# Transformer trunk: pooled and top-k attention, gated delta rule, two feed-forward sublayers

A Trainium2 kernel in Tile, and a series of changes to it. Each change is traced through the code, then its result is given.

`Trunk.run` goes through four sublayers, even, feed-forward, odd and feed-forward, and gives each its input as `h`, eight "h4" tiles holding high and low parts. Every large product is three float32r matmuls (`mm3`) into a PSUM bank of tag "main", "chain" or "side", with weights loaded by DMA and split by ScalarE and either VectorE or GpSimd. Smaller chains such as `attend`, `pooled`, `k_chain` and `side` are Python generators kept in `self.gens`; each `self.pump()` advances every one by its rate, which fixes where their instructions stand in the code order between projections. Tiles of one tag share the number of slots that `BUFS` or a `bufs` argument gives, and Tile orders the engines from the reads and writes of each tile. `self.after` and `self.behind` add explicit order edges, and the odd sublayer's projection loop runs under `manual_schedule`.

## The inputs

The reference program's inputs, by name, type and shape:

~~~text
x: float32 [1, 512, 1024]
c: float32 [1, 1024]
e_mod_w: float32 [1, 1024, 3072]
e_mod_b: float32 [1, 3072]
e_w_in: float32 [1, 1024, 1476]
e_pool_w: float32 [1, 4, 128, 128]
e_pool_scale: float32 [1, 512]
e_kv_norm: float32 [1, 128]
e_w_uk: float32 [1, 8, 128, 64]
e_w_uv: float32 [1, 8, 128, 64]
e_w_out: float32 [1, 1024, 1024]
e_ln_g: float32 [1, 1024]
e_ln_b: float32 [1, 1024]
o_mod_w: float32 [1, 1024, 3072]
o_mod_b: float32 [1, 3072]
o_w_in: float32 [1, 1024, 4112]
o_conv_w: float32 [1, 4, 3072]
o_a_log: float32 [1, 8]
o_dt_bias: float32 [1, 8]
o_out_norm: float32 [1, 128]
o_w_out: float32 [1, 1024, 1024]
o_ln_g: float32 [1, 1024]
o_ln_b: float32 [1, 1024]
f_mod_w: float32 [2, 1024, 3072]
f_mod_b: float32 [2, 3072]
f_w_up: float32 [2, 1024, 5376]
f_conv_w: float32 [2, 3, 5376]
f_conv_b: float32 [2, 5376]
f_w_down: float32 [2, 2688, 1024]
f_ln_g: float32 [2, 1024]
f_ln_b: float32 [2, 1024]
~~~

## The kernel

This version passes the check below. Parts that the changes do not touch are left out, as marked.

~~~python
import math
from contextlib import ExitStack
import concourse.bass as bass
import concourse.tile as tile
from concourse import bass_utils, mybir
from concourse.masks import make_identity, make_lower_triangular, make_upper_triangular
from concourse._compat import with_exitstack
F32 = mybir.dt.float32
F32R = mybir.dt.float32r
AF = mybir.ActivationFunctionType
ALU = mybir.AluOpType
P = 128
S = 512
D = 1024
NB = S // P
KC = D // P
DFF = 2688
NF = DFF // P
ALPHA = 4.0 ** 0.25
LN_EPS = 1e-5
RMS_EPS = 1e-6
class Trunk:
    def __init__(self, ctx, tc, a, out, subs):
        self.tc, self.nc, self.a, self.out, self.subs = tc, tc.nc, a, out, subs
        pool = lambda name, **k: ctx.enter_context(tc.tile_pool(name=name, **k))
# ... lines 26 to 38 left out
        self.gate_d = self.dram.tile([1, D], F32, name="gate_d")
    def nm(self, s):
        self.uid += 1
        return f"{s}_{self.uid}"
    def after(self, inst, prev):
        self.tc.add_manual_dep(inst.ins, prev.ins.name, mybir.DependencyInfo(mybir.DependencyClass.NoSync, mybir.DependencyReason.DATA), reason="order")
    def behind(self, inst, prev):
        self.tc.add_manual_dep(inst.ins, prev.ins.name, mybir.DependencyInfo(mybir.DependencyClass.Sync, mybir.DependencyReason.DATA), reason="order")
    def go(self, gen, rate=1):
        item = [gen, rate]
        self.gens.append(item)
        return item
    def pump(self, n=1):
        for _ in range(n):
            for item in list(self.gens):
                for _ in range(item[1]):
                    if next(item[0], self) is self:
                        self.gens.remove(item)
                        break
    def drain(self):
        while self.gens:
            self.pump()
    BUFS = {"wr": 3, "wh": 5, "wl": 5, "h4": 8, "g4": 14, "t": 5, "c": 5, "x": 4, "xn": 2, "gate": 1, "mr": 2, "acc": 1}
    def b(self, tag, shape, dt=F32):
        return self.big.tile(shape, dt, tag=tag, name=self.nm(tag), bufs=self.BUFS[tag])
    def s(self, shape, tag, dt=F32, bufs=2):
        return self.sm.tile(shape, dt, tag=tag, name=self.nm(tag), bufs=bufs)
    def ps(self, tag="chain"):
        return self.psum.tile([P, 512], F32, tag=tag, name=self.nm(tag), bufs={"main": 4, "chain": 3, "side": 1}[tag])
    def split(self, src, shape, htag, ltag, lo_eng=None):
        nc = self.nc
        hi, lo = self.b(htag, shape, F32R), self.b(ltag, shape, F32R)
        nc.scalar.activation(hi, src, AF.Copy)
        (lo_eng or nc.vector).tensor_tensor(lo, src, hi.bitcast(F32), op=ALU.subtract)
        return hi, lo
    def mm3(self, ps, l, r, start, stop):
        mm = self.nc.tensor.matmul
        inst = mm(ps, l[0], r[0], start=start, stop=False)
        mm(ps, l[0], r[1], start=False, stop=False)
        mm(ps, l[1], r[0], start=False, stop=stop)
        return inst
    def raw_w(self, src, c0, n=P):
        raw = self.b("wr", [P, KC, n])
        self.nc.sync.dma_start(raw, src[:, c0:c0 + n].rearrange("(k p) n -> p k n", p=P))
        return raw
    def load_w(self, src, c0, n=P, lo_eng=None, tags=("wh", "wl")):
        return self.split(self.raw_w(src, c0, n), [P, KC, n], *tags, lo_eng)
    def load_rows(self, src, r0, tags=("wh", "wl"), lo_eng=None):
        raw = self.b("wr", [P, D])
        self.nc.sync.dma_start(raw, src[r0:r0 + P, :])
        return self.split(raw, [P, D], *tags, lo_eng)
    FIRST = 5
    ORDER = [(t[0], int(t[1])) for t in ("g0 g1 g2 g3 g4 k0 k1 k2 k3 k4 k5 k6 k7 q0 q1 q2 q3 g5 "
                                         "q4 q5 q6 q7 v0 v1 v2 v3 v4 v5 v6 v7 g6 g7").split()]
    QUIET = [("q", 4), ("q", 5), ("q", 6), ("q", 7)]
    YS = [("v", 0), ("v", 2), ("v", 4), ("v", 6)]
    def tiles(self, kind):
        if kind == "f":
            return [(n * P, P) for f in range(NF) for n in (f, NF + f)]
        if kind == "o":
            col = {"g": 3 * D, "k": D, "q": 0, "v": 2 * D}
            return [(4 * D, 16)] + [(col[k] + n * P, P) for k, n in self.ORDER]
        return [(1152, P), (1280, P), (1408, 68), (1024, P)] + [(512 + j * P, P) for j in range(4)] + [(j * P, P) for j in (3, 2, 1, 0)]
    def prefetch(self, i, lo_eng=None):
        self.pre = []
        if i < len(self.subs):
            kind, l = self.subs[i]
            src = self.a[{"e": "e_w_in", "o": "o_w_in", "f": "f_w_up"}[kind]][l]
            self.pre = [self.load_w(src, *t, lo_eng) for t in self.tiles(kind)[:self.FIRST]]
    TURN = {0: 2, 2: 3}
    def proj(self, ps, w, h, cols=slice(0, S), ks=range(KC)):
        for k in ks:
            inst = self.mm3(ps[:, cols], [t[:, k, :] for t in w], [t[k // 2][:, k % 2, cols] for t in h], k == 0, k == KC - 1)
        return inst
    def projs(self, src, tiles, h, start=None, lo_eng=None):
        nc = self.nc
        first = self.FIRST if start is None else 4
        ws, pss = [], []
        if start is None:
            ws = self.pre
            pss = [self.ps("main" if n < 4 else "side") for n in range(first)]
            for n, (t, w, p) in enumerate(zip(tiles, ws, pss)):
                inst = self.proj(p[:t[1]], w, h, slice(0, S // 2))
                if n in self.TURN:
                    self.after(self.turns[self.TURN[n]], inst)
            self.turns = {}
        else:
            done = [0] * first
            made = 0
            next(start)
            for b, nk in enumerate(self.BLOCKS):
                made += nk
                for t in tiles[len(ws):min(first, len(ws) + 2)]:
                    ws.append(self.load_w(src, *t, nc.gpsimd))
                    pss.append(self.ps("main" if len(pss) < 4 else "side"))
                todo = list(enumerate(zip(tiles, ws, pss)))
                late = b == len(self.BLOCKS) - 2
                if late:
                    next(start)
                for n, (t, w, p) in todo:
                    self.proj(p[:t[1]], w, h, ks=range(done[n], made))
                    done[n] = made
                if not late and b + 1 < len(self.BLOCKS):
                    next(start)
        AHEAD, ROOM = 2, int(self.kind == "o")
        eng = lambda n: lo_eng[n] if isinstance(lo_eng, list) else lo_eng
        ahead = [self.load_w(src, *t, eng(first + n)) for n, t in enumerate(tiles[first:first + AHEAD])]
        raws = [self.raw_w(src, *t) for t in tiles[first + AHEAD:first + AHEAD + ROOM]]
        for t, w, p in zip(tiles, ws, pss):
            if start is None:
                self.proj(p[:t[1]], w, h, slice(S // 2, S))
            yield p[:t[1]]
        for n in range(first, len(tiles)):
            m = tiles[n][1]
            p = self.ps("main")
            self.proj(p[:m], ahead.pop(0), h)
            if n + AHEAD + ROOM < len(tiles):
                raws.append(self.raw_w(src, *tiles[n + AHEAD + ROOM]))
            if raws:
                raw = raws.pop(0)
                ahead.append(self.split(raw, list(raw.shape), "wh", "wl", eng(n + AHEAD)))
            yield p[:m]
    def load_x(self, tb, t, c):
        self.nc.sync.dma_start(t, self.a["x"][0, tb * P:(tb + 1) * P, c])
        return t
    def columns(self, parts, name):
        nc = self.nc
        st = self.s([P, P], "stage")
        inst = nc.gpsimd.memset(st, 0.0)
        if self.started is not None:
            self.after(inst, self.started)
# ... lines 170 to 175 left out
        o = self.const.tile([P, r], F32, name=name)
        nc.vector.tensor_copy(o[:, :r], p[:, :r])
        return o
    def setup(self):
        nc, a, c = self.nc, self.a, self.const
        self.xs = [self.b("x", [P, D]) for _ in range(NB)]
        self.ident = c.tile([P, P], F32, name="ident")
        make_identity(nc, self.ident)
        self.junk = c.tile([P, P], F32, name="junk")
        nc.vector.memset(self.junk, 1.0)
        self.ones = c.tile([P, P], F32R, name="ones")
        nc.vector.tensor_copy(self.ones, self.junk)
        self.mhalf = c.tile([P, 32], F32, name="mhalf")
# ... lines 189 to 194 left out
    def params(self):
        a = self.a
        parts = []
        for i, (kind, l) in enumerate(self.subs):
            parts.append((a[kind + "_mod_b"][l, 0:2 * D].rearrange("(r p) -> r p", p=P), 16))
            parts.append((a[kind + "_ln_g"][l].rearrange("(r p) -> r p", p=P), 8))
            parts.append((a[kind + "_ln_b"][l].rearrange("(r p) -> r p", p=P), 8))
        self.pc = self.columns(parts, "pc")
# ... lines 203 to 233 left out
    def mod_cols(self, i, j, parts=None):
        nc = self.nc
        if parts is None:
            parts = yield from self.mod_acc(i, j)
            yield
        o = self.s([P, KC], f"modc{j}")
        for q in range(2):
            self.sum_rows(parts[q], o[:, 4 * q:4 * q + 4])
            yield
        nc.vector.tensor_tensor(o, o, self.pc[:, 32 * i + 8 * j:32 * i + 8 * j + 8], op=ALU.add)
        return o
    def sum_rows(self, acc, out, tag="side"):
        n = out.shape[1]
        p = self.ps(tag)
        for k in range(n):
            self.nc.tensor.transpose(p[:, k * P:(k + 1) * P], acc[:, k * P:(k + 1) * P], self.ident)
        self.nc.vector.tensor_reduce(out, p[:, :n * P].rearrange("p (k n) -> p k n", n=P), op=ALU.add, axis=mybir.AxisListType.X)
    def mod_gb(self, i, sums=(None, None)):
# ... lines 252 to 254 left out
        G = self.s([P, KC], "G")
        nc.vector.tensor_scalar(G, sc, 1.0, None, op0=ALU.add)
        B = sh
        if i > 0:
            c0 = 32 * (i - 1) + 16
            B = self.s([P, KC], "B")
# ... lines 261 to 289 left out
    def before_o(self, i):
        return i + 1 < len(self.subs) and self.subs[i + 1][0] == "o"
    def sums(self, i):
        sc = yield from self.mod_acc(i, 1, "t")
        sh = yield from self.mod_acc(i, 0, "t", "c")
        self.ahead = (sh, sc)
    def side(self, i):
        nxt = i + 1 if i + 1 < len(self.subs) else None
        if self.subs[i][0] == "o":
            if nxt is not None:
                yield from self.mod_gb(nxt, self.ahead)
            yield from self.affine(i)
            self.gate = self.b("gate", [P, D])
            self.nc.sync.dma_start(self.gate, self.gate_d.partition_broadcast(P))
            return
        yield from self.affine(i)
        yield from self.mod_gate(i)
        if i == 0:
            self.params()
        if nxt is not None:
            yield from self.mod_gb(nxt)
        if self.before_o(i):
            yield from self.mod_gate(nxt, True)
    def new_h(self):
        return ([self.b("h4", [P, 2, S], F32R) for _ in range(4)], [self.b("h4", [P, 2, S], F32R) for _ in range(4)])
    def make_h(self, tb, xn, h):
        nc = self.nc
        G, B = self.GB
# ... lines 318 to 335 left out
    BLOCKS = (2, 2, 1, 1, 1, 1)
# ... lines 337 to 427 left out
    def load_ln(self, i, *tags):
        kind, l = self.subs[i]
        self.lng, self.lnb = (self.b(t, [P, D]) for t in tags)
        for t, n in ((self.lng, "_ln_g"), (self.lnb, "_ln_b")):
            self.nc.sync.dma_start(t, self.a[kind + n][l:l + 1, :].partition_broadcast(P))
    def affine(self, i):
        if i > 0:
            self.load_ln(i - 1, "gate", "acc")
            for n, x in enumerate(self.xs):
                inst = self.nc.gpsimd.tensor_tensor(x, x, self.lng, op=ALU.mult)
                if n == 0:
                    self.behind(inst, self.hold or self.made)
                yield
                self.nc.gpsimd.tensor_tensor(x, x, self.lnb, op=ALU.add)
                yield
    def ffn(self, i, l, h):
# ... lines 444 to 469 left out
        LAST = 5
        def mms(tb, q, f, w, g):
            return self.mm3(pss[tb][q], [t[:, f % 2, tb * P:(tb + 1) * P] for t in g],
                            [t[:, q * 512:(q + 1) * 512] for t in w], f == 0, f == NF - 1)
# ... lines 474 to 476 left out
        for j in range(len(gs)):
# ... lines 478 to 480 left out
            for f in range(2 * j, 2 * j + n):
                w = self.load_rows(a["f_w_down"][l], f * P, ("wh", "wl") if f <= NF - LAST else ("g4", "g4"))
                if f < NF - LAST:
                    for tb in range(NB):
                        for q in range(2):
                            mms(tb, q, f, w, g)
                    self.pump()
                else:
                    late.append((f, w, g))
# ... lines 490 to 501 left out
    def run(self):
        self.setup()
        h = self.new_h()
        for i, (kind, l) in enumerate(self.subs):
            self.begin = self.start(h) if i == 0 else None
            self.kind = kind
            self.mod_off_dve = kind != "f"
            self.hold = None
            h = {"e": self.even, "o": self.odd, "f": self.ffn}[kind](i, l, h)
    def out_proj(self, i, wsrc, lhs):
        kept = self.BUFS["wh"]
        pss = {}
        def mms(tb, q, f, start, stop):
            return self.mm3(pss[tb][q], lhs(tb, f), [t[:, q * 512:(q + 1) * 512] for t in w[f]], start, stop)
# ... lines 516 to 527 left out
        for f in again:
            w[f] = self.load_rows(wsrc, f * P, ("g4", "g4"), self.nc.gpsimd)
        turned = []
        for tb in (0, 1):
# ... lines 532 to 534 left out
        for tb in (2, 3):
            pss[tb] = [self.ps("main") for _ in range(2)]
            for q in range(2):
                for n, f in enumerate(order):
                    inst = mms(tb, q, f, f == order[0], f == order[-1])
                    if (tb, q, n) in ((2, 1, 4), (3, 0, 6)):
                        self.after(inst, turned[tb - 2])
            if tb == 3:
                self.prefetch(i + 1, self.nc.gpsimd)
            self.epilogue(i, tb, pss[tb], hn)
            turned.append(self.turned)
    def out_proj2(self, i, wsrc, lhs, xs=None):
        pss = [[] for _ in range(NB)]
        def load(q, g, *tags):
            raw = self.b("wr", [P, 2, 512])
            self.nc.sync.dma_start(raw, wsrc[2 * g * P:(2 * g + 2) * P, q * 512:(q + 1) * 512].rearrange("(k p) n -> p k n", p=P))
            return self.split(raw, [P, 2, 512], *tags)
        def mms(tb, q, f, w):
            return self.mm3(pss[tb][q], lhs(tb, f), [t[:, f % 2, :] for t in w[f // 2]], f == 0, f == KC - 1)
        w = [load(0, g, "wh", "wl") for g in range(2)]
        for tb in range(NB):
            pss[tb].append(self.ps("main"))
            for f in range(KC):
                mms(tb, 0, f, w)
                if tb == 0 and f in (1, 3):
                    w.append(load(0, len(w), "wh", "wl"))
                if f == KC - 1:
                    self.residual(tb, 0, pss[tb][0], xs and xs(tb))
                yield
        hn = self.hn = self.new_h() if i + 1 < len(self.subs) else None
        w = [load(1, 0, "wh", "wl")] + [load(1, g, "g4", "g4") for g in range(1, 4)]
        turned = []
        for tb in range(NB):
            pss[tb].append(self.ps(("chain", "side", "main", "main")[tb]))
            for f in range(KC):
                inst = mms(tb, 1, f, w)
                if tb > 1 and f == 4:
                    self.after(inst, turned[tb - 2])
            if tb == NB - 1:
                self.prefetch(i + 1, self.nc.gpsimd)
            self.epilogue(i, tb, (None, pss[tb][1]), hn)
            turned.append(self.turned)
    def even(self, i, l, h):
        nc, a = self.nc, self.a
        mm, tr = nc.tensor.matmul, nc.tensor.transpose
        NEG = -1e30
        PAD = 16
        kvn = self.s([P, P], "kvn", bufs=1)
        nc.sync.dma_start(kvn, a["e_kv_norm"][l:l + 1, :].partition_broadcast(P))
        psc = self.columns([(a["e_pool_scale"][l].rearrange("(g p) -> g p", p=P), 4)], "psc")
        inv = self.s([P, 16], "inv", bufs=1)
        for t in range(15):
            nc.gpsimd.memset(inv[:, t:t + 1], 1.0 / (t + 1))
        mb0 = self.s([P, P], "mb0", bufs=1)
        nc.gpsimd.memset(mb0, 0.0)
        nc.gpsimd.memset(mb0[:64, 64:], NEG)
        out = self.projs(a["e_w_in"][l], self.tiles("e"), h, self.begin, nc.gpsimd)
        qi = self.b("g4", [P, 2, S])
        for j in range(2):
# ... lines 594 to 598 left out
        wr = self.b("t", [P, S])
        nc.scalar.activation(wr[64:68, :], p[64:68], AF.Copy, scale=1.0 / 16)
        wi = self.s([P, 16], "wi", bufs=1)
        mb12 = self.b("g4", [P, 5, P])
        mb = [mb0, mb12[:, :2, :].rearrange("p c n -> p (c n)"), mb12[:, 2:, :].rearrange("p c n -> p (c n)"), self.b("c", [P, S])]
        def topk():
            for tb in range(1, NB):
                acc = mb[tb]
                for r in range(16):
                    m8 = self.s([P, 8], "m8")
                    nc.vector.max(m8, acc)
                    nc.vector.match_replace(acc, m8, acc, -3e38)
                    if r % 8 == 7:
                        yield
                nc.vector.tensor_scalar(acc, acc, -2e38, NEG, op0=ALU.is_gt, op1=ALU.mult)
        def scores():
            p = self.ps()
            for tb in range(NB):
                tr(p[:, 4 * tb:4 * tb + 4], wr[64:68, tb * P:(tb + 1) * P], self.ident[64:68, 64:68])
            nc.vector.tensor_copy(wi, p[:, :16])
            for tb in range(1, NB):
                n = (tb + 1) * P
                acc = mb[tb]
                for ih in (0, 2, 1, 3):
                    b0 = (ih % 2) * 64
                    p = self.ps("main")
                    mm(p[:, :n], qi[b0:b0 + 64, ih // 2, tb * P:(tb + 1) * P], ki[b0:b0 + 64, :n], start=True, stop=True)
                    r = self.b("c", [P, S])
                    nc.scalar.activation(r[:, :n], p[:, :n], AF.Relu)
                    s = wi[:, 4 * tb + ih:4 * tb + ih + 1]
                    if ih == 0:
                        nc.vector.tensor_scalar(acc, r[:, :n], s, None, op0=ALU.mult)
                    else:
                        nc.vector.scalar_tensor_tensor(acc, r[:, :n], s, acc, op0=ALU.mult, op1=ALU.add)
                nc.vector.memset(acc[:64, n - 64:n], NEG)
                if tb == 1:
                    self.go(topk())
                yield
        ck = self.b("g4", [P, 2, S])
        ckn, cknT = ck[:, 0, :].rearrange("p (j r) -> p j r", r=P), ck[:, 1, :]
        ct = self.b("t", [P, S])
        nc.scalar.activation(ct, next(out), AF.Copy)
        def latent():
# ... lines 642 to 646 left out
            for tb in range(NB):
                c = slice(tb * P, (tb + 1) * P)
                nc.scalar.activation(self.junk, p[:, c], AF.Square, accum_out=ss[:, tb:tb + 1])
            nc.vector.tensor_scalar(ss, ss, 1.0 / P, RMS_EPS, op0=ALU.mult, op1=ALU.add)
            nc.gpsimd.tensor_tensor(ss, ss, self.mhalf[:, :NB], op=ALU.pow)
            for tb in range(NB):
                nc.vector.scalar_tensor_tensor(ckn[:, tb, :], p[:, tb * P:(tb + 1) * P], ss[:, tb:tb + 1], kvn, op0=ALU.mult, op1=ALU.mult)
# ... lines 654 to 665 left out
        def keys():
            for j in range(4):
                p = self.ps()
                mm(p, wk[:, 2 * j:2 * j + 2, :], cknT, start=True, stop=True)
                nc.scalar.activation(kT[j // 2][:, j % 2, :], p, AF.Copy)
                yield
            for tb in range(NB):
                p = self.ps()
                mm(p, cknT[:, tb * P:(tb + 1) * P], wv, start=True, stop=True)
                nc.scalar.activation(vs[tb // 2][:, tb % 2, :], p, AF.Copy)
                yield
        self.go(scores())
        self.go(latent())
        self.go(self.side(i), 2)
        kT, vs = ([self.b("x", [P, 2, S]) for _ in range(2)] for _ in range(2))
        for j in range(4):
            if j == 1:
                self.go(keys(), 2)
            nc.scalar.activation(qT[j // 2][:, j % 2, :], next(out), AF.Copy)
            self.pump()
        yh = [self.b("g4", [P, 2, S], F32R) for _ in range(4)]
        yl = [self.b("g4", [P, 2, S], F32R) for _ in range(4)]
        TT = ("main", "chain", "chain", "chain")
        LT = ("main", "main", "chain", "chain")
        def attend(tb, j, gap):
            n = (tb + 1) * P
            cols = slice(tb * P, n)
            both = 2 * n <= S
            lgs = self.b("h4", [P, 2, n])
            ps = [self.ps(LT[tb])[:, :n] for _ in range(2)]
            for e in range(2):
                r = slice(64 * e, 64 * e + 64)
                mm(ps[e], qT[j // 2][r, j % 2, cols], kT[j // 2][r, j % 2, :n], start=True, stop=True)
            for e in range(2):
                lg = lgs[:, e, :]
                mx = self.s([P, 2], "mx", bufs=12)
                nc.vector.tensor_tensor_reduce(lg, ps[e], mb[tb], -0.125, 3e38, op0=ALU.add, op1=ALU.min, accum_out=mx[:, 0:1])
                nc.scalar.activation(lg, lg, AF.Exp, bias=mx[:, 0:1], scale=-1.0, accum_out=mx[:, 1:2])
                nc.vector.reciprocal(mx[:, 1:2], mx[:, 1:2])
                nc.gpsimd.tensor_scalar(lg, lg, mx[:, 1:2], 1.0, op0=ALU.mult, op1=ALU.mult)
            for _ in range(gap):
                yield
            pT = self.b("h4", [P, tb + 1, 2, P])
            ps = [self.ps(TT[tb]) for _ in range(1 if both else 2)]
            for e in range(2):
                for c in range(tb + 1):
                    c0 = c * P + (e * n if both else 0)
                    tr(ps[0 if both else e][:, c0:c0 + P], lgs[:, e, c * P:(c + 1) * P], self.ident)
            if both:
                nc.scalar.activation(pT, ps[0][:, :2 * n].rearrange("p (e c t) -> p c e t", e=2, t=P), AF.Copy)
            else:
                for e in range(2):
                    nc.scalar.activation(pT[:, :, e, :], ps[e][:, :n].rearrange("p (c t) -> p c t", t=P), AF.Copy)
            yield
            p = self.ps()[:, :P]
            for e in range(2):
                hd = 2 * j + e
                for c in range(tb + 1):
                    mm(p[64 * e:64 * e + 64, :], vs[c // 2][:, c % 2, hd * 64:(hd + 1) * 64], pT[:, c, e, :], start=c == 0, stop=c == tb)
            hi, lo = yh[2 + j // 2][:, j % 2, cols], yl[2 + j // 2][:, j % 2, cols]
            nc.scalar.activation(hi, p, AF.Copy)
            nc.vector.tensor_tensor(lo, p, hi.bitcast(F32), op=ALU.subtract)
        def pooled(gi, p):
            u = self.b("g4", [P, PAD + S])
            nc.gpsimd.memset(u[:, :PAD], 0.0)
            nc.scalar.activation(u[:, PAD:], p, AF.Copy)
            src = u
            for st in range(gi + 1):
                lag = 1 << st
                dst = self.b("g4", [P, PAD + S])
                nc.gpsimd.memset(dst[:, :lag], 0.0)
                nc.gpsimd.tensor_tensor(dst[:, lag:], src[:, lag:], src[:, :PAD + S - lag], op=ALU.add)
                src = dst
            w = 2 << gi
            m = self.b("t", [P, S])
            nc.vector.scalar_tensor_tensor(m, src[:, PAD:], 1.0 / w, u[:, PAD:], op0=ALU.mult, op1=ALU.subtract)
            nc.vector.tensor_tensor(m[:, :w - 1], src[:, PAD:PAD + w - 1], inv[:, :w - 1], op=ALU.mult)
            nc.vector.tensor_tensor(m[:, :w - 1], m[:, :w - 1], u[:, PAD:PAD + w - 1], op=ALU.subtract)
            for _ in range(3):
                yield
            p = self.ps()
            mm(p, wp[:, gi, :], m, start=True, stop=True)
            hi, lo = yh[gi // 2][:, gi % 2, :], yl[gi // 2][:, gi % 2, :]
            nc.scalar.activation(hi, p, AF.Copy, scale=psc[:, gi:gi + 1])
            nc.vector.scalar_tensor_tensor(lo, p, psc[:, gi:gi + 1], hi.bitcast(F32), op0=ALU.mult, op1=ALU.subtract)
        for j, gi in enumerate((3, 2, 1, 0)):
            self.go(pooled(gi, next(out)))
            self.pump()
            if j > 0:
                self.go(attend(0, j - 1, 2))
        self.go(attend(0, 3, 2))
        for j in range(4):
            self.go(attend(1, j, 2))
            self.pump()
        first = self.out_proj2(i, a["e_w_out"][l], lambda tb, f: [t[f // 2][:, f % 2, tb * P:(tb + 1) * P] for t in (yh, yl)],
                               lambda tb: self.load_x(tb, self.b("t", [P, 512]), slice(0, 512)))
        for n in range(8):
            self.go(attend(2 + n // 4, n % 4, 2))
            self.pump()
            for _ in range(2):
                next(first)
        for n in range(4):
            self.pump()
            for _ in range(2):
                next(first)
        self.drain()
        self.xs = [self.b("x", [P, D]) for _ in range(NB)]
        for tb, x in enumerate(self.xs):
            c = slice(512, D)
            self.load_x(tb, x[:, c], c)
        for _ in first:
            pass
        return self.hn
    def odd(self, i, l, h):
        nc, a = self.nc, self.a
        win = a["o_w_in"][l]
        H = 8
        mm, tr = nc.tensor.matmul, nc.tensor.transpose
        def k1(name, n=P):
            return self.s([P, n], name, bufs=1)
        def bc(ap, n):
            return ap.unsqueeze(2).to_broadcast([P, ap.shape[1], n])
        def over(ap, m):
            return ap.unsqueeze(1).to_broadcast([P, m, ap.shape[1]])
# ... lines 790 to 796 left out
        NH = NB * H
# ... lines 798 to 807 left out
        dram = lambda name, shape: self.dram.tile(shape, F32, name=name)
# ... lines 809 to 812 left out
        def gate(hd, p):
            gt = self.b("t", [P, S])
            inst = nc.scalar.activation(gt, p, AF.Silu)
            if self.exp is not None:
                self.after(inst, self.exp)
            nc.sync.dma_start(og_d[hd], gt)
            return inst
        def scalars(ba, silu):
            p = self.ps()
            for tb in range(NB):
# ... lines 823 to 827 left out
            bz, az, be, ae = z[:, :NH], z[:, NH:], e[:, :NH], e[:, NH:]
            nc.vector.scalar_tensor_tensor(e, z, -1.0, z, op0=ALU.mult, op1=ALU.min)
            inst = nc.scalar.activation(e, e, AF.Exp)
            self.after(inst, silu)
            self.exp = nc.scalar.activation(alg, alg, AF.Exp)
            self.after(self.exp, inst)
            nc.vector.tensor_scalar(t1, ae, 2.0, None, op0=ALU.add)
# ... lines 835 to 865 left out
        def decays(heads):
            for hd in heads:
                p = self.ps()
                for n, r in enumerate(self.rows):
                    mm(p, sel[:, hd, :], r[0], start=n == 0, stop=n == 1)
                nc.vector.tensor_tensor(v4(p), v4(p), bc(hcol(gc, hd), P), op=ALU.subtract)
                nc.scalar.activation(p, p, AF.Abs)
                inst = nc.scalar.activation(dec(hd), v4(p), AF.Exp, scale=-1.0)
                self.after(inst, self.exp)
                self.exp = inst
        def conv(c0, p, out=None):
            n = c0 // P
            t = self.b("t", [P, S])
            nc.scalar.activation(t, p, AF.Identity, scale=cw[:, 72 + n:73 + n])
            for k in (1, 2, 3):
                nc.vector.scalar_tensor_tensor(t[:, k:], p[:, :S - k], cw[:, 24 * (3 - k) + n:24 * (3 - k) + n + 1], t[:, k:], op0=ALU.mult, op1=ALU.add)
            late.append(lambda: nc.scalar.activation(t if out is None else out, t, AF.Silu))
            return t
        def silu():
            for fn in late:
                inst = fn()
                self.after(inst, self.exp)
                if self.hold is None:
                    self.hold = inst
            late.clear()
        def tok_major(src):
            p = self.ps()
            for tb in range(NB):
                tr(pc(p, tb), pc(src, tb), self.ident)
            return p
        def sumsq(p, ss, hd):
            for tb in range(NB):
                nc.scalar.activation(self.junk, pc(p, tb), AF.Square, accum_out=ss[:, tb * H + hd:tb * H + hd + 1])
# ... lines 899 to 904 left out
        def k_chain(hd):
            for _ in range(3 if hd < 2 else 2):
                yield
            p = tok_major(kh(hd))
            sumsq(p, ssk, hd)
            rsqrt(rk, ssk, hd)
            kd = self.b("c", [P, NB, P])
            nc.vector.tensor_tensor(kd, v4(p), bc(hcol(er, hd), P), op=ALU.mult)
            put(kd_d, hd, kd)
            nc.gpsimd.tensor_tensor(hcol(rb, hd), hcol(rk, hd), hcol(beta, hd), op=ALU.mult)
            nc.gpsimd.tensor_tensor(hcol(br2, hd), hcol(rb, hd), hcol(rk, hd), op=ALU.mult)
            yield
            p = self.ps()
            for tb in range(NB):
                mm(pc(p, tb), pc(kh(hd), tb), pc(kh(hd), tb), start=True, stop=True)
            for tb in range(NB):
                nc.vector.scalar_tensor_tensor(A(hd)[:, tb, :], pc(p, tb), br2[:, tb * H + hd:tb * H + hd + 1], dec(hd)[:, tb, :], op0=ALU.mult, op1=ALU.mult)
            nc.sync.dma_start(a_d[hd].rearrange("t c s -> c t s"), A(hd))
        def rsqrt(out, ss, hd):
            nc.vector.tensor_scalar(hcol(out, hd), hcol(ss, hd), RMS_EPS, None, op0=ALU.add)
            nc.gpsimd.tensor_tensor(hcol(out, hd), hcol(out, hd), self.mhalf[:, :NB], op=ALU.pow)
        def v_chain(hd, v):
            yield
            if hd < H - 2:
                yield
            p = tok_major(v)
            vb = self.b("c", [P, NB, P])
            nc.vector.tensor_tensor(vb, v4(p), bc(hcol(rb, hd), P), op=ALU.mult)
            put(vb_d, hd, vb)
        def q_chain(hd):
            yield
            yield
            sumsq(tok_major(qh(hd)), ssq, hd)
            rsqrt(fq, ssq, hd)
            yield
            p = self.ps()
            for tb in range(NB):
                mm(pc(p, tb), pc(kh(hd), tb), pc(qh(hd), tb), start=True, stop=True)
            at = self.b("c", [P, NB, P])
            nc.vector.tensor_tensor(at, v4(p), dec(hd), op=ALU.mult)
            nc.gpsimd.tensor_tensor(at, at, over(up, NB), op=ALU.mult)
            put(at_d, hd, at)
        def invert():
            ad = a_d.rearrange("h t c s -> (h t) c s")
            As = self.b("xn", [P, 32, 32])
            Xs = self.b("xn", [P, 32, 32])
            for q in range(NB):
                r = slice(32 * q, 32 * q + 32)
                nc.sync.dma_start(As[r], ad[:, r, r])
            nc.vector.memset(Xs, 0.0)
            nc.vector.memset(Xs.rearrange("p i j -> p (i j)")[:, ::33], 1.0)
            yield
            for j in range(31):
                n, m = 31 - j, j + 1
                t = self.b("c", [P, 256])
                tv = t[:, :n * m].rearrange("p (i k) -> p i k", k=m)
                nc.vector.tensor_tensor(tv, As[:, j + 1:, j:j + 1].to_broadcast([P, n, m]), Xs[:, j:j + 1, :m].to_broadcast([P, n, m]), op=ALU.mult)
                nc.vector.tensor_tensor(Xs[:, j + 1:, :m], Xs[:, j + 1:, :m], tv, op=ALU.subtract)
                if j in (9, 16, 23):
                    yield
            nc.vector.tensor_copy(As, Xs.rearrange("p i j -> p j i"))
            nc.sync.dma_start(x_d.rearrange("q b i j -> (q b) i j"), Xs)
            nc.sync.dma_start(xt_d.rearrange("q b i j -> (q b) i j"), As)
        Xc = []
        def y_chain(pr):
            if pr == 0:
                Xc.append(self.b("xn", [P, NH, 32]))
                for q in range(NB):
                    nc.sync.dma_start(Xc[0][32 * q:32 * q + 32], x_d[q].rearrange("b i j -> i b j"))
            Yt.extend(pairs(1))
            nc.gpsimd.memset(Yt[pr], 0.0)
            A, y = (t[pr].rearrange("p e t s -> p (e t) s") for t in (At, Yt))
            blocks = range(2 * NB)
            for q in range(NB):
                r = slice(32 * q, 32 * q + 32)
                nc.sync.dma_start(y[r, :, r], xt_d[q, 2 * NB * pr:2 * NB * (pr + 1)].rearrange("b i j -> i b j"))
            yield
            yield
            p = self.ps()
            for n in blocks:
                c = y[:, n, :].rearrange("p (a b c) -> p a b c", b=2, c=32)[:, :, 1, :]
                mm(p[:, 64 * n:64 * n + 64], A[:, n, :], c, start=True, stop=True)
            s1 = self.b("c", [P, 2 * NB, 2, 32])
            nc.scalar.activation(s1, p.rearrange("p (n a c) -> p n a c", a=2, c=32), AF.Copy)
            yield
            p = self.ps()
            for a, r in ((0, slice(0, 32)), (1, slice(64, 96))):
                for n in blocks:
                    mm(p[r, 32 * n:32 * n + 32], Xc[0][r, 2 * NB * pr + n, :], s1[r, n, a, :], start=True, stop=True)
            for a, r in ((0, slice(0, 32)), (1, slice(64, 96))):
# ... lines 995 to 1004 left out
            nc.scalar.activation(x64, w64(p), AF.Copy)
            nc.scalar.activation(z64, w64(q), AF.Copy, scale=-1.0)
            yield
            p = self.ps()
            for n in blocks:
                mm(c64(p, n), x64[:, n, :], z64[:, n, :], start=True, stop=True)
            nc.scalar.activation(y[:64, :, 64:], w64(p), AF.Copy)
        silus, late, self.exp, self.rows = [], [], None, ([], [])
        sel = self.b("xn", [H, H, P], F32R)
        nc.vector.tensor_copy(sel, self.ident[:H, :H].unsqueeze(2).to_broadcast([H, H, P]))
        lo = [nc.gpsimd] * (len(self.ORDER) + 1)
        for kind, n in self.QUIET:
            lo[1 + self.ORDER.index((kind, n))] = nc.vector
        todo = []
        E = mybir.EngineType
        with self.tc.manual_schedule(engines={E.PE, E.Activation, E.DVE}):
            out = self.projs(win, self.tiles("o"), h, self.begin, lo)
            ba = self.b("c", [16, S])
            nc.scalar.activation(ba, next(out), AF.Copy)
            for kind, hd in self.ORDER:
                p = next(out)
                if kind == "g":
                    silus.append(gate(hd, p))
                    if hd == 0:
                        todo = scalars(ba, silus[0])
                        next(todo)
                    elif hd == 4:
                        for _ in todo:
                            pass
                        self.go(self.side(i))
                elif kind == "k":
                    conv(D + hd * P, p, kh(hd))
                    if hd < 3:
                        decays(range(3 * hd, min(H, 3 * hd + 3)))
                    self.go(k_chain(hd))
                elif kind == "q":
                    if hd % 2 == 0:
                        qT += pairs(1)
                    conv(hd * P, p, qh(hd))
                    self.go(q_chain(hd))
                    if hd == 3:
                        self.go(invert())
                    if hd == 7:
                        nc.vector.scalar_tensor_tensor(c2, br2, -1.0, eg, op0=ALU.mult, op1=ALU.mult)
                else:
                    self.go(v_chain(hd, conv(2 * D + hd * P, p)))
                    if hd == 3:
                        nc.vector.tensor_scalar(fq, fq, P ** -0.5, None, op0=ALU.mult)
                if (kind, hd) in self.YS:
                    self.go(y_chain(self.YS.index((kind, hd))))
                self.pump()
                if (kind, hd) not in self.ORDER[5:7]:
                    silu()
        self.drain()
        state = self.b("acc", [P, H, P])
        ys = {}
        def load(d, tag, tb):
            t = self.b(tag, [P, H, P])
            src = d[:, :, tb * P:(tb + 1) * P].rearrange("h p s -> p h s") if d is og_d else d[tb].rearrange("p (h d) -> p h d", d=P)
            for hs in (slice(0, 4), slice(4, H)) if tb == 0 and d is not og_d else (slice(0, H),):
                nc.sync.dma_start(t[:, hs, :], src[:, hs, :])
            return t
        def step(tb, grp, vb, kd, at):
# ... lines 1068 to 1072 left out
            col = lambda t, hd: t[:, tb * H + hd:tb * H + hd + 1]
            st, R = state[:, gs, :], vb[:, gs, :]
            if tb > 0:
                p = ps()
                for n, hd in enumerate(hs):
                    mm(pc(p, n), kh(hd)[:, cs], st[:, n, :], start=True, stop=True)
                for n, hd in enumerate(hs):
                    nc.vector.scalar_tensor_tensor(R[:, n, :], pc(p, n), col(c2, hd), R[:, n, :], op0=ALU.mult, op1=ALU.add)
                p = ps()
                o = self.b("c", [P, 4, P])
                for n, hd in enumerate(hs):
                    mm(pc(p, n), qh(hd)[:, cs], st[:, n, :], start=True, stop=True)
                for n, hd in enumerate(hs):
                    nc.scalar.activation(o[:, n, :], pc(p, n), AF.Copy, scale=col(eg, hd))
                yield
            p = ps()
            for n, hd in enumerate(hs):
                mm(pc(p, n), Y(hd)[:, tb, :], R[:, n, :], start=True, stop=True)
            vp = self.b("c", [P, 4, P])
            nc.scalar.activation(vp, v4(p), AF.Copy)
            yield
            if tb < NB - 1:
                p = ps()
                for n, hd in enumerate(hs):
                    mm(pc(p, n), kd[:, hd, :], vp[:, n, :], start=True, stop=True)
                for n, hd in enumerate(hs):
                    if tb > 0:
                        nc.vector.scalar_tensor_tensor(st[:, n, :], st[:, n, :], col(el, hd), pc(p, n), op0=ALU.mult, op1=ALU.add)
                if tb == 0:
                    nc.vector.tensor_copy(st, v4(p))
            p = ps()
            for n, hd in enumerate(hs):
                mm(pc(p, n), at[:, hd, :], vp[:, n, :], start=True, stop=True)
            if tb > 0:
# ... lines 1107 to 1110 left out
        def out_norm(tb, o, og):
            ss = self.s([P, H], "oss")
            for hd in range(H):
                nc.scalar.activation(self.junk, o[:, hd, :], AF.Square, accum_out=ss[:, hd:hd + 1])
            f = fq[:, tb * H:(tb + 1) * H]
            nc.vector.tensor_tensor(ss, ss, f, op=ALU.mult)
# ... lines 1117 to 1158 left out
_INS = ["x", "c", "e_mod_w", "e_mod_b", "e_w_in", "e_pool_w", "e_pool_scale", "e_kv_norm", "e_w_uk", "e_w_uv", "e_w_out",
# ... lines 1160 to 1162 left out
def trunk_kernel(ctx: ExitStack, tc: tile.TileContext, a, out, subs=(("e", 0), ("f", 0), ("o", 0), ("f", 1))):
    Trunk(ctx, tc, a, out, subs).run()
def kernel(**inputs):
# ... lines 1166 to 1170 left out
    for name in _INS:
        arr = _np.ascontiguousarray(inputs[name])
        arrays[f"in_{name}_dram"] = arr
        aps[name] = nc.dram_tensor(f"in_{name}_dram", arr.shape, mybir.dt.from_np(arr.dtype), kind="ExternalInput").ap()
    out = nc.dram_tensor("out_0_dram", (1, S, D), F32, kind="ExternalOutput").ap()
# ... lines 1176 to 1180 left out
~~~

## The check

Each version is built for the chip and then run in the instruction-level simulator with its race detector on. The run must end, and the outputs must be finite and agree with the reference within bounds. A version can fail by a data race (a PSUM bank conflict among them), a semaphore race, a deadlock, NaN or inf, wrong values, a read of memory that it has not written, or a refusal by the build. The simulator fills memory that was never written with NaN and refuses most reads of bytes that still belong to an earlier tile. Tile gives a tile its slot at its first write; tiles of one tag take their slots in the order in which the code first writes them, while other ready work may be reordered; a deadlock over slots is found when the kernel is built.

## Change 1, to the kernel above

~~~diff
--- before.py
+++ after.py
@@ -98,7 +98,7 @@
         if kind == "o":
             col = {"g": 3 * D, "k": D, "q": 0, "v": 2 * D}
             return [(4 * D, 16)] + [(col[k] + n * P, P) for k, n in self.ORDER]
-        return [(1152, P), (1280, P), (1408, 68), (1024, P)] + [(512 + j * P, P) for j in range(4)] + [(j * P, P) for j in (3, 2, 1, 0)]
+        return [(1152, P), (1280, P), (1408, 68), (1024, P)] + [(512 + j * P, P) for j in range(4)] + [(j * P, P) for j in (1, 0, 3, 2)]
     def prefetch(self, i, lo_eng=None):
         self.pre = []
         if i < len(self.subs):
@@ -705,7 +705,7 @@
                 nc.gpsimd.tensor_scalar(lg, lg, mx[:, 1:2], 1.0, op0=ALU.mult, op1=ALU.mult)
             for _ in range(gap):
                 yield
-            pT = self.b("h4", [P, tb + 1, 2, P])
+            pT = self.b("h4" if tb else "c", [P, tb + 1, 2, P])
             ps = [self.ps(TT[tb]) for _ in range(1 if both else 2)]
             for e in range(2):
                 for c in range(tb + 1):
@@ -748,21 +748,16 @@
             hi, lo = yh[gi // 2][:, gi % 2, :], yl[gi // 2][:, gi % 2, :]
             nc.scalar.activation(hi, p, AF.Copy, scale=psc[:, gi:gi + 1])
             nc.vector.scalar_tensor_tensor(lo, p, psc[:, gi:gi + 1], hi.bitcast(F32), op0=ALU.mult, op1=ALU.subtract)
-        for j, gi in enumerate((3, 2, 1, 0)):
+        for j, gi in enumerate((1, 0, 3, 2)):
             self.go(pooled(gi, next(out)))
             self.pump()
-            if j > 0:
-                self.go(attend(0, j - 1, 2))
-        self.go(attend(0, 3, 2))
-        for j in range(4):
-            self.go(attend(1, j, 2))
-            self.pump()
+            self.go(attend(0, j, 2))
         first = self.out_proj2(i, a["e_w_out"][l], lambda tb, f: [t[f // 2][:, f % 2, tb * P:(tb + 1) * P] for t in (yh, yl)],
                                lambda tb: self.load_x(tb, self.b("t", [P, 512]), slice(0, 512)))
-        for n in range(8):
-            self.go(attend(2 + n // 4, n % 4, 2))
+        for n, steps in enumerate((0, 1, 1, 1, 1, 1, 1, 2, 2, 2, 2, 2)):
+            self.go(attend(1 + n // 4, n % 4, 2))
             self.pump()
-            for _ in range(2):
+            for _ in range(steps):
                 next(first)
         for n in range(4):
             self.pump()
~~~

This change reorders the pooled tiles to (1, 0, 3, 2), takes pT from "c" for tb 0, starts each attend(0, j) in the pooled loop, and moves the attend(1, j) calls into the out_proj2 loop. Two things are to be checked: whether the "main" banks and "h4" slots that attend(0, j) takes come free without waiting on later projections, and whether yh and yl are written before first reads them.

`self.go(attend(0, j, 2))` stands after its trip's pump, so attend(0,0) takes its first step in the pump of j = 1 and attend(0,1) in that of j = 2. Each calls `self.ps(LT[tb])` twice, and LT[0] is "main": together they hold all four banks. Those banks are emptied only by `nc.vector.tensor_tensor_reduce(lg, ps[e], mb[tb], ...)`, whose write is the first into `lgs = self.b("h4", [P, 2, n])`. "h4" has 8 slots, and h fills them with four high and four low tiles.

The projection for gi = 2 is issued by `next(out)` at j = 3 and reads all eight h tiles over k = 0 to 7. Its `p = self.ps("main")` comes after attend(0,1)'s banks and finds none free. The projection waits for a reduction, the reduction for an "h4" slot, and the slot for this projection. The circle is closed.

yh and yl are in order: f = 0 of tb 0 is read at n = 1 and pooled(0) ends at n = 0; f = 7 is read at n = 7 and attend(0,3) ends at n = 3.

Verdict: it deadlocks.

Result: the version deadlocked.

~~~text
DeadlockException: Deadlock detected!
Tile stage_1008_5202 (needed by I-5203, InstMemset from kernel.py::167) is waiting for a slot of tag 'stage' of pool 'small' (bufs=2); all of that tag's slots are held by stage_556_2385, stage_558_2392.
Tile x_490_2032 (needed by I-2036, InstDMACopy from kernel.py::162) is waiting for a slot of tag 'x' of pool 'big' (bufs=4); all of that tag's slots are held by x_119_551, x_120_552, x_121_553, x_122_554.
Tile h4_272_1138 (needed by I-1144, InstCustomDveAnt from kernel.py::702) is waiting for a slot of tag 'h4' of pool 'big' (bufs=8); all of that tag's slots are held by h4_10_102, h4_11_103, h4_12_104, h4_13_105, h4_14_106, h4_15_107, h4_16_108, h4_9_101.
[cut]
~~~

## Change 2, to the kernel above

~~~diff
--- before.py
+++ after.py
@@ -1036,18 +1036,27 @@
                     conv(D + hd * P, p, kh(hd))
                     if hd < 3:
                         decays(range(3 * hd, min(H, 3 * hd + 3)))
+                    if hd > 1:
+                        silu()
+                    if hd == 2:
+                        side = self.go(self.side(i))
                     self.go(k_chain(hd))
                 elif kind == "q":
                     if hd % 2 == 0:
                         qT += pairs(1)
                     conv(hd * P, p, qh(hd))
+                    silu()
                     self.go(q_chain(hd))
-                    if hd == 3:
+                    if hd in (0, 6):
+                        side[1] = hd // 6
+                    if hd == 2:
                         self.go(invert())
                     if hd == 7:
                         nc.vector.scalar_tensor_tensor(c2, br2, -1.0, eg, op0=ALU.mult, op1=ALU.mult)
                 else:
-                    self.go(v_chain(hd, conv(2 * D + hd * P, p)))
+                    v = conv(2 * D + hd * P, p)
+                    silu()
+                    self.go(v_chain(hd, v))
                     if hd == 3:
                         nc.vector.tensor_scalar(fq, fq, P ** -0.5, None, op0=ALU.mult)
                 if (kind, hd) in self.YS:
~~~

This change adds earlier silu() calls, a start of self.side(i) at k2 whose rate becomes 0 at q0 and 1 at q6, and moves the start of invert() from q3 to q2. Two things are to be checked: whether affine updates self.xs exactly once in the odd sublayer, and whether invert issues its reads of a_d only after every k_chain has issued its write.

The branch `elif hd == 4:` for kind "g" still holds `self.go(self.side(i))`, and ORDER has g4 before k2. The new line at k2 therefore appends a second generator of side(2). Each one executes `yield from self.affine(i)`, which with i = 2 loads ln_g and ln_b of sublayer 1 and, for each of the four x tiles, multiplies and adds in place on gpsimd. The rate 0 from q0 only pauses the second one; `side[1] = hd // 6` restores 1 at q6, and later pumps and `self.drain()` run both to their end. Every x receives two multiplications and two additions, (x·g + b)·g + b in place of x·g + b. Tile orders these writes one after another, so no race appears, and the residual values are finite but wrong.

invert is in order. k_chain(7) is pumped at k7, q0, q1 and q2, and its fourth step issues the write of a_d. invert is appended at q2, behind k_chain(7) in `self.gens`, so its reads of a_d follow that write in the same pump.

Verdict: it gives wrong values.

Result: the version gave wrong values.

~~~text
output 0 (1, 512, 1024): relative error 5.525e-02 (under 2e-2 is asked for); farthest at (0, 397, 587): 4.000194072723389 for 4.840493202209473
~~~

## Change 3, to the kernel above

~~~diff
--- before.py
+++ after.py
@@ -98,7 +98,7 @@
         if kind == "o":
             col = {"g": 3 * D, "k": D, "q": 0, "v": 2 * D}
             return [(4 * D, 16)] + [(col[k] + n * P, P) for k, n in self.ORDER]
-        return [(1152, P), (1280, P), (1408, 68), (1024, P)] + [(512 + j * P, P) for j in range(4)] + [(j * P, P) for j in (3, 2, 1, 0)]
+        return [(1152, P), (1280, P), (1408, 68), (1024, P)] + [(512 + j * P, P) for j in range(4)] + [(j * P, P) for j in (1, 0, 3, 2)]
     def prefetch(self, i, lo_eng=None):
         self.pre = []
         if i < len(self.subs):
@@ -691,7 +691,7 @@
             n = (tb + 1) * P
             cols = slice(tb * P, n)
             both = 2 * n <= S
-            lgs = self.b("h4", [P, 2, n])
+            lgs = self.b("h4" if tb else "c", [P, 2, n])
             ps = [self.ps(LT[tb])[:, :n] for _ in range(2)]
             for e in range(2):
                 r = slice(64 * e, 64 * e + 64)
@@ -705,7 +705,7 @@
                 nc.gpsimd.tensor_scalar(lg, lg, mx[:, 1:2], 1.0, op0=ALU.mult, op1=ALU.mult)
             for _ in range(gap):
                 yield
-            pT = self.b("h4", [P, tb + 1, 2, P])
+            pT = self.b("h4" if tb else "c", [P, tb + 1, 2, P])
             ps = [self.ps(TT[tb]) for _ in range(1 if both else 2)]
             for e in range(2):
                 for c in range(tb + 1):
@@ -748,21 +748,16 @@
             hi, lo = yh[gi // 2][:, gi % 2, :], yl[gi // 2][:, gi % 2, :]
             nc.scalar.activation(hi, p, AF.Copy, scale=psc[:, gi:gi + 1])
             nc.vector.scalar_tensor_tensor(lo, p, psc[:, gi:gi + 1], hi.bitcast(F32), op0=ALU.mult, op1=ALU.subtract)
-        for j, gi in enumerate((3, 2, 1, 0)):
+        for j, gi in enumerate((1, 0, 3, 2)):
             self.go(pooled(gi, next(out)))
             self.pump()
-            if j > 0:
-                self.go(attend(0, j - 1, 2))
-        self.go(attend(0, 3, 2))
-        for j in range(4):
-            self.go(attend(1, j, 2))
-            self.pump()
+            self.go(attend(0, j, 2))
         first = self.out_proj2(i, a["e_w_out"][l], lambda tb, f: [t[f // 2][:, f % 2, tb * P:(tb + 1) * P] for t in (yh, yl)],
                                lambda tb: self.load_x(tb, self.b("t", [P, 512]), slice(0, 512)))
-        for n in range(8):
-            self.go(attend(2 + n // 4, n % 4, 2))
+        for n, steps in enumerate((0, 1, 1, 1, 1, 1, 1, 2, 2, 2, 2, 2)):
+            self.go(attend(1 + n // 4, n % 4, 2))
             self.pump()
-            for _ in range(2):
+            for _ in range(steps):
                 next(first)
         for n in range(4):
             self.pump()
~~~

This change reorders the pooled tiles to (1, 0, 3, 2), takes lgs and pT from "c" for tb 0, and spreads the attend calls differently over the pooled and out_proj2 loops. Two things are to be checked: whether the five "c" slots serve mb[3], lgs and pT without a circular wait, and whether each block of yh and yl is written before first issues the matmul reading it.

mb[3] is first written in the third step of scores and keeps one "c" slot until attend(3, j), which leaves four. The tb 0 tiles are first written in the order lgs0, lgs1, pT0, lgs2, pT1, lgs3, pT2, pT3. The fifth, pT1, can take the slot that `tr` on lgs0 frees; lgs3 and pT2 can take, in either order, those that `tr` on lgs1 and the value matmul reading pT0 free; pT3 can take the one that `tr` on lgs2 frees. Each freeing instruction stands earlier in the code than the tile it serves, so every wait points backwards. The reductions write "c", so they return their "main" banks while h still fills "h4"; "h4" is first asked for by attend(1,0), after the pooled loop's fourth `next(out)`.

`first` begins at n = 1 with f = 0, and pooled(0) made its fourth step at n = 0. f = 2 and f = 3 are read at n = 3 and n = 4; pooled(2) ends at n = 2, pooled(3) at n = 1. Block f = 7 of tb 0 is read at n = 7 and written at n = 3; of tb 1, read at n = 11 and written at n = 6. tb 2's f = 4 comes three trips into the second loop, and attend(2,0) ended at n = 7. tb 3 follows `self.drain()`.

Verdict: it passes the check.

Result: the version passed the check.

## Change 4, to the kernel above

~~~diff
--- before.py
+++ after.py
@@ -979,7 +979,6 @@
                 r = slice(32 * q, 32 * q + 32)
                 nc.sync.dma_start(y[r, :, r], xt_d[q, 2 * NB * pr:2 * NB * (pr + 1)].rearrange("b i j -> i b j"))
             yield
-            yield
             p = self.ps()
             for n in blocks:
                 c = y[:, n, :].rearrange("p (a b c) -> p a b c", b=2, c=32)[:, :, 1, :]
@@ -1015,9 +1014,8 @@
         lo = [nc.gpsimd] * (len(self.ORDER) + 1)
         for kind, n in self.QUIET:
             lo[1 + self.ORDER.index((kind, n))] = nc.vector
-        todo = []
-        E = mybir.EngineType
-        with self.tc.manual_schedule(engines={E.PE, E.Activation, E.DVE}):
+        side, todo = None, []
+        with self.tc.manual_schedule(engines={mybir.EngineType.PE}):
             out = self.projs(win, self.tiles("o"), h, self.begin, lo)
             ba = self.b("c", [16, S])
             nc.scalar.activation(ba, next(out), AF.Copy)
@@ -1031,7 +1029,6 @@
                     elif hd == 4:
                         for _ in todo:
                             pass
-                        self.go(self.side(i))
                 elif kind == "k":
                     conv(D + hd * P, p, kh(hd))
                     if hd < 3:
~~~

This change removes one yield from y_chain, limits manual_schedule to the PE engine, and deletes the start of self.side(i) at g4. Two things are to be checked: whether mod_gb, affine and the load of self.gate run before the odd sublayer's results depend on them, and whether Activation and DVE work, in an order Tile may choose, frees the slots that the fixed PE order needs.

`self.pump()` and `self.drain()` advance only what `self.go` put into `self.gens`. The deleted line at g4 put side(2) there, and the new `side, todo = None, []` puts in nothing. affine multiplies and adds in place, so two starts would scale x twice; the passing kernel therefore has one start in its odd sublayer, and it is this one. Without it, the four x tiles never receive ln_g and ln_b of sublayer 1. `self.mod_gb(nxt, self.ahead)` for sublayer 3 is not executed either, and self.gate goes on naming an older tile, because its load from gate_d stands in the same branch of side. The odd sublayer and the one after it then compute on stale values, without any race or unwritten read.

Activation and DVE work still frees what PE needs. Tiles of one tag take slots in code order, PE runs in code order, and an instruction emptying a bank, such as conv's read of `p`, depends on matmuls before it. y_chain's first matmuls still follow the loads into `y`. So the build ends, and the values are wrong.

Verdict: it gives wrong values.

Result: the version gave wrong values.

~~~text
output 0 (1, 512, 1024): relative error 6.310e-01 (under 2e-2 is asked for); farthest at (0, 196, 903): -3.738234043121338 for 2.9675960540771484
~~~

## Change 5, on top of change 3

~~~diff
--- before.py
+++ after.py
@@ -705,7 +705,7 @@
                 nc.gpsimd.tensor_scalar(lg, lg, mx[:, 1:2], 1.0, op0=ALU.mult, op1=ALU.mult)
             for _ in range(gap):
                 yield
-            pT = self.b("h4" if tb else "c", [P, tb + 1, 2, P])
+            pT = self.b("h4", [P, tb + 1, 2, P])
             ps = [self.ps(TT[tb]) for _ in range(1 if both else 2)]
             for e in range(2):
                 for c in range(tb + 1):
~~~

This change takes pT from "h4" again for every tb, while lgs for tb 0 stays in "c". Two things are to be checked: whether the first write of pT in attend(0, j) can get an "h4" slot without blocking a projection that still reads h, and whether the "h4" order of pT and the later lgs tiles lets each slot be released in turn.

lgs of attend(0, j) is a "c" tile, so its `tensor_tensor_reduce` needs no "h4" slot and gives both "main" banks back while h fills all eight. pT is first written in the third step, behind the two yields of `for _ in range(gap):`. attend(0,0) is appended after the pump of j = 0, so that step falls in the pump of j = 3, and `next(out)` of j = 3, the last projection, stands before it. Every reader of h precedes the first new "h4" claim; the projection needs a "main" bank, which the copies into u and the reductions empty without "h4".

At n = 0 both attend(0,3) and attend(1,0) take their first step; from n = 1 one attend starts per pump. Its lgs lives from step one to the `tr` of step three, its pT from step three to the value matmul of step four: three lgs and two pT, five of eight slots. Claims go pT(0,0), pT(0,1), lgs(1,0), pT(0,2), lgs(1,1), pT(0,3), pT(1,0), lgs(1,2). The ninth, pT(1,1), comes at n = 3, and pT(0,0) was read for the last time at n = 0. Releases therefore stand before the claims they serve.

Verdict: it passes the check.

Result: the version passed the check.

## Change 6, to the kernel above

~~~diff
--- before.py
+++ after.py
@@ -548,7 +548,7 @@
         def load(q, g, *tags):
             raw = self.b("wr", [P, 2, 512])
             self.nc.sync.dma_start(raw, wsrc[2 * g * P:(2 * g + 2) * P, q * 512:(q + 1) * 512].rearrange("(k p) n -> p k n", p=P))
-            return self.split(raw, [P, 2, 512], *tags)
+            return self.split(raw, [P, 2, 512], *tags, self.nc.gpsimd)
         def mms(tb, q, f, w):
             return self.mm3(pss[tb][q], lhs(tb, f), [t[:, f % 2, :] for t in w[f // 2]], f == 0, f == KC - 1)
         w = [load(0, g, "wh", "wl") for g in range(2)]
@@ -623,7 +623,7 @@
                     b0 = (ih % 2) * 64
                     p = self.ps("main")
                     mm(p[:, :n], qi[b0:b0 + 64, ih // 2, tb * P:(tb + 1) * P], ki[b0:b0 + 64, :n], start=True, stop=True)
-                    r = self.b("c", [P, S])
+                    r = p
                     nc.scalar.activation(r[:, :n], p[:, :n], AF.Relu)
                     s = wi[:, 4 * tb + ih:4 * tb + ih + 1]
                     if ih == 0:
@@ -696,13 +696,14 @@
             for e in range(2):
                 r = slice(64 * e, 64 * e + 64)
                 mm(ps[e], qT[j // 2][r, j % 2, cols], kT[j // 2][r, j % 2, :n], start=True, stop=True)
+            mx = self.s([P, 4], "mx", bufs=8)
             for e in range(2):
                 lg = lgs[:, e, :]
-                mx = self.s([P, 2], "mx", bufs=12)
-                nc.vector.tensor_tensor_reduce(lg, ps[e], mb[tb], -0.125, 3e38, op0=ALU.add, op1=ALU.min, accum_out=mx[:, 0:1])
-                nc.scalar.activation(lg, lg, AF.Exp, bias=mx[:, 0:1], scale=-1.0, accum_out=mx[:, 1:2])
-                nc.vector.reciprocal(mx[:, 1:2], mx[:, 1:2])
-                nc.gpsimd.tensor_scalar(lg, lg, mx[:, 1:2], 1.0, op0=ALU.mult, op1=ALU.mult)
+                nc.vector.tensor_tensor_reduce(lg, ps[e], mb[tb], -0.125, 3e38, op0=ALU.add, op1=ALU.min, accum_out=mx[:, e:e + 1])
+                nc.scalar.activation(lg, lg, AF.Exp, bias=mx[:, e:e + 1], scale=-1.0, accum_out=mx[:, 2 + e:3 + e])
+            nc.vector.reciprocal(mx[:, 2:], mx[:, 2:])
+            for e in range(2):
+                nc.gpsimd.tensor_scalar(lgs[:, e, :], lgs[:, e, :], mx[:, 2 + e:3 + e], 1.0, op0=ALU.mult, op1=ALU.mult)
             for _ in range(gap):
                 yield
             pT = self.b("h4", [P, tb + 1, 2, P])
@@ -718,9 +719,9 @@
                     nc.scalar.activation(pT[:, :, e, :], ps[e][:, :n].rearrange("p (c t) -> p c t", t=P), AF.Copy)
             yield
             p = self.ps()[:, :P]
-            for e in range(2):
-                hd = 2 * j + e
-                for c in range(tb + 1):
+            for c in range(tb + 1):
+                for e in range(2):
+                    hd = 2 * j + e
                     mm(p[64 * e:64 * e + 64, :], vs[c // 2][:, c % 2, hd * 64:(hd + 1) * 64], pT[:, c, e, :], start=c == 0, stop=c == tb)
             hi, lo = yh[2 + j // 2][:, j % 2, cols], yl[2 + j // 2][:, j % 2, cols]
             nc.scalar.activation(hi, p, AF.Copy)
@@ -733,12 +734,12 @@
             for st in range(gi + 1):
                 lag = 1 << st
                 dst = self.b("g4", [P, PAD + S])
-                nc.gpsimd.memset(dst[:, :lag], 0.0)
-                nc.gpsimd.tensor_tensor(dst[:, lag:], src[:, lag:], src[:, :PAD + S - lag], op=ALU.add)
+                nc.gpsimd.memset(dst[:, :PAD], 0.0)
+                nc.vector.tensor_tensor(dst[:, PAD:], p if st == 0 else src[:, PAD:], src[:, PAD - lag:PAD - lag + S], op=ALU.add)
                 src = dst
             w = 2 << gi
             m = self.b("t", [P, S])
-            nc.vector.scalar_tensor_tensor(m, src[:, PAD:], 1.0 / w, u[:, PAD:], op0=ALU.mult, op1=ALU.subtract)
+            nc.vector.scalar_tensor_tensor(m, src[:, PAD:], 1.0 / w, p, op0=ALU.mult, op1=ALU.subtract)
             nc.vector.tensor_tensor(m[:, :w - 1], src[:, PAD:PAD + w - 1], inv[:, :w - 1], op=ALU.mult)
             nc.vector.tensor_tensor(m[:, :w - 1], m[:, :w - 1], u[:, PAD:PAD + w - 1], op=ALU.subtract)
             for _ in range(3):
~~~

This change moves out_proj2's low-part subtraction to gpsimd, applies Relu in place in PSUM, merges the mx tiles, interleaves the two heads' value matmuls, and puts the pooled sums on the vector engine. Two things are to be checked: whether each head's start flag in p leaves the other head's open accumulation intact, and whether the shifted reads in pooled see zeros in the first PAD columns.

The value matmuls write `p[64 * e:64 * e + 64, :]`: head 0 on partitions 0–63, head 1 on 64–127. With c outermost, head 1's `start=c == 0` is issued while head 0's group is open in the same bank. The Trainium skill's page "PSUM — Partial Sum Buffer" states that a starting matmul clears the written-bits over its bank only in the 32-partition quadrants it writes. Head 1 clears quadrants 2 and 3, head 0 lives in 0 and 1, so both sums over tb + 1 blocks stay intact.

In pooled, u has columns 0–15 cleared and p copied to 16–527; each dst has columns 0–15 cleared and 16–527 written by the vector add. The shifted read starts at PAD - lag, with lag 1, 2, 4 or 8, so no lower than column 8, inside the zeros. The first add and m each take one PSUM operand, p, beside an SBUF tile.

The Relu rewrites fp32 words of its own bank before the vector reads them. mx keeps minima in columns 0–1 and sums in 2–3. gpsimd subtracts SBUF tiles only.

Verdict: it passes the check.

Result: the version passed the check.

## Change 7, on top of change 6

~~~diff
--- before.py
+++ after.py
@@ -734,8 +734,8 @@
             for st in range(gi + 1):
                 lag = 1 << st
                 dst = self.b("g4", [P, PAD + S])
-                nc.gpsimd.memset(dst[:, :PAD], 0.0)
-                nc.vector.tensor_tensor(dst[:, PAD:], p if st == 0 else src[:, PAD:], src[:, PAD - lag:PAD - lag + S], op=ALU.add)
+                nc.gpsimd.memset(dst[:, :lag], 0.0)
+                nc.gpsimd.tensor_tensor(dst[:, lag:], src[:, lag:], src[:, :PAD + S - lag], op=ALU.add)
                 src = dst
             w = 2 << gi
             m = self.b("t", [P, S])
~~~

This change returns the lagged additions in pooled to gpsimd, clearing only the first lag columns of dst and adding over the rest. Two things are to be checked: whether the memset and the addition together write every column of dst that a later stage reads, and whether gpsimd touches only SBUF operands while p stays valid until m is computed from it.

dst has PAD + S = 528 columns. `nc.gpsimd.memset(dst[:, :lag], 0.0)` writes columns 0 to lag - 1 and the addition writes lag to 527, so every column is written before it becomes src. Both inputs, `src[:, lag:]` and `src[:, :PAD + S - lag]`, are 528 - lag wide. In u, columns 0–15 are zero; in each dst, columns from lag to 15 are sums of two zero columns, and those below lag are cleared. The next lag, at most 8, therefore still shifts zeros in, and gi + 1 stages give a sum over w = 2 << gi columns.

The gpsimd operands are dst and src, and src starts as u: all "g4" tiles of the SBUF pool, with p in none of them. The Trainium skill's page "PSUM — Partial Sum Buffer" denies GpSimd any PSUM access, and none occurs here. p is read by ScalarE for u and by VectorE as the single PSUM operand of m. Both stand before the first yield, and `p = self.ps()` rebinds the name only after three. Tile holds the "main" bank until m's read, and nothing from u to m asks for another bank.

Verdict: it passes the check.

Result: the version passed the check.
